# A change to a kernel

A Trainium2 kernel in Tile for eight cores. Each change is traced through the code before it is run; then its result is given, and at the end why.

## The inputs

From the reference program:

~~~python
D_MODEL = 2048
BATCH = 1
SEQ = 256
DEPTH = 2
S5_WIDTH = D_MODEL
S5_GROUP = 16
S5_GROUPS = S5_WIDTH // S5_GROUP
S5_STATE = 64
S5_DT_MIN = 1e-3
S5_DT_MAX = 1e-1
ATT_HEADS = 16
ATT_HEAD_DIM = D_MODEL // ATT_HEADS
Q_LORA = 512
KV_LORA = 512
IDX_HEADS = 16
IDX_DIM = 128
IDX_TOPK = 256
Q_BLOCK = 128
DSA_IN_WIDTH = Q_LORA + KV_LORA + IDX_DIM + IDX_HEADS
REL_BUCKETS = 32
REL_MAX_DIST = 128
MOE_GROUPS = 4
MOE_PER_GROUP = 8
MOE_EXPERTS = MOE_GROUPS * MOE_PER_GROUP
MOE_TOPK = 2
MOE_FF = 256
DN_ALPHA = (2 * DEPTH) ** 0.25
DN_BETA = (8 * DEPTH) ** -0.25
N_S5_LAYERS = (DEPTH + 1) // 2
N_DSA_LAYERS = DEPTH // 2
LN_EPS = 1e-5
RMS_EPS = 1e-6
kernel_name = "hybrid_s5_dsa_hmoe_deepnorm"
~~~

## The kernel

This version passes the check below. Parts that the changes do not touch are left out, as marked.

~~~python
import math
import numpy as np
import concourse.bass as bass
from concourse import mybir
F32 = mybir.dt.float32
F32R = mybir.dt.float32r
BF = mybir.dt.bfloat16
A = mybir.AluOpType
AF = mybir.ActivationFunctionType
X = mybir.AxisListType.X
G8 = [list(range(8))]
ALPHA = 4.0 ** 0.25
MAGIC = 12582912.0
BIG = 1.0e30
def input_shard_spec():
    c = ("core_a", "core_b", "hbm")
    return {
        "s5_w_in": (None, None, c),
        "s5_w_glu": (None, None, c),
        "s5_w_out": (None, None, c),
        "s5_a_re": (None, c, None),
        "s5_a_im": (None, c, None),
# ... lines 23 to 32 left out
    }
def _bucket_onehot():
    rel = np.maximum(255 + 112 - np.arange(624), 0)
    nf = np.maximum(rel, 1).astype(np.float32)
    large = 16 + (np.log(nf / np.float32(16)) / np.float32(math.log(8.0)) * np.float32(16)).astype(np.int32)
    large = np.minimum(large, 31)
    b = np.where(rel < 16, rel, large)
    oh = np.zeros((32, 624), np.float32)
    oh[b, np.arange(624)] = 1.0
    return oh
def _consts():
    p = np.arange(128)
    ident = (p[:, None] == p[None]).astype(np.float32)
    ltri = (p[:, None] < p[None]).astype(np.float32)
    ones = np.ones((128, 128), np.float32)
    rep = (p[:, None] == (p[None] % 32)).astype(np.float32)
    flip = (p[:, None] == (p // 16 * 16 + 15 - p % 16)[None]).astype(np.float32)
    bfc = np.concatenate([ident, ltri, ones, rep, flip], 1)
    msum = (p[:, None] % 16 == p[None] % 16).astype(np.float32)
    sel32 = (p[:, None] % 32 == np.arange(32)[None]).astype(np.float32)
    mhalf = np.full((128, 2), -0.5, np.float32)
    hsel = ((p // 32)[:, None] == np.arange(4)[None]).astype(np.float32)
    iot = np.tile(np.arange(256, dtype=np.float32), (128, 1))
    s = np.arange(256)
    spos = np.tile(((s % 32) // 16 * 128 + (s // 32) * 16 + s % 16).astype(np.float32), (128, 1))
    fc = np.concatenate([iot, ident, msum, sel32, hsel, spos, rep, mhalf], 1)
    q = np.arange(32)
    qpos = np.stack([(q // 16) * 128 + r * 16 + q % 16 for r in range(8)]).astype(np.float32)
    return bfc, fc, qpos
def _k(tc, ins, outs, dbg=None, stop=None):
    nc = tc.nc
    import ml_dtypes
    bfc_n, fc_n, qpos_n = _consts()
    bfc_d = nc.inline_tensor(bfc_n.astype(ml_dtypes.bfloat16), name="bfc")
    fc_d = nc.inline_tensor(fc_n, name="fc")
    qpos_d = nc.inline_tensor(qpos_n, name="qposc")
    pid = nc.sync.partition_id()
    def exch(*parts):
        with tc.collective(replica_groups=G8, shared_outs=[p[0] for p in parts], sems=len(parts)) as cc:
            incs = [
                cc.remote_dma_broadcast_einops(dst, src() if callable(src) else src, remote_sem=cc.sems[i], sizes={"p": 16} if "p)" in "".join(kw.values()) else None, **kw)
                for i, (dst, src, kw) in enumerate(parts)
            ]
            for i, p in enumerate(parts):
                cc.wait_inc(cc.sems[i], incs[i], acquire=[p[0]])
    cp = tc.sbuf_pool(name="const", bufs=1)
    cp_ = cp.__enter__()
# ... lines 80 to 84 left out
    KB = 1024
    serial = [0]
    class Region:
        def __init__(self, *ranges):
            self.free = [list(r) for r in ranges]
            self.known = {}
            serial[0] += 1
            self.id = serial[0]
        def tile(self, shape, dt, name, bufs=1):
            if name not in self.known:
                per = int(np.prod(shape[1:])) * mybir.dt.size(dt)
                per = (per + 127) // 128 * 128
                size = per * bufs
                for r in self.free:
                    if r[1] - r[0] >= size:
                        self.known[name] = r[0]
                        r[0] += size
                        break
                else:
                    raise ValueError(f"no room for {name}: {size} in {self.free}")
            nm = f"{name}_{self.id}"
            return mw_.tile(shape, dt, name=nm, tag=nm, offset=self.known[name], bufs=bufs)
    R_GU = (0, 64 * KB)
    R_DN = (64 * KB, 96 * KB)
    R_W1 = (96 * KB, 133 * KB)
    R_WO = (133 * KB, 141 * KB)
    R_AC = (141 * KB, 189 * KB + 512)
    def ps(shape, dt=F32):
        return pp_.tile(shape, dt, name="psb", tag="b")
    def hold(dst, src):
        nc.gpsimd.tensor_copy(dst, src)
    oh_d = nc.inline_tensor(_bucket_onehot().astype(ml_dtypes.bfloat16), name="ohc")
    bfc = cp_.tile([128, 640], BF, name="bfc")
    ident, ltri, ones, rep, flip = (bfc[:, i * 128 : (i + 1) * 128] for i in range(5))
    fc = cp_.tile([128, fc_n.shape[1]], F32, name="fc")
    iot, identf, msum = fc[:, 0:256], fc[:, 256:384], fc[:, 384:512]
    sel32 = fc[:, 512:544]
    hsel = fc[:, 544:548]
    spos = fc[:, 548:804]
    repf = fc[:, 804:932]
    mhalf = fc[:, 932:934]
    ohqp = {}
# ... lines 127 to 129 left out
    def load_late_consts(l):
        for nm in ("ln_mix_g", "ln_mix_b", "ln_ffn_g", "ln_ffn_b"):
            t = cp_.tile([128, 256], BF, name=f"{nm}{l}")
            src = ins[nm][l].rearrange("(r c) -> r c", r=8).unsqueeze(1).broadcast_to([8, 16, 256])
            nc.sync.dma_start(out=t[:], in_=src)
            lnw[nm, l] = t
        t = cp_.tile([128, 16, 36], BF, name=f"wr{l}")
        nc.sync.dma_start(out=t[:, :, 0:4], in_=ins["moe_w_group"][l].rearrange("(k p) e -> p k e", p=128))
        nc.sync.dma_start(out=t[:, :, 4:36], in_=ins["moe_w_expert"][l].rearrange("(k p) e -> p k e", p=128))
        wr[l] = t
        b = cp_.tile([32, 36], BF, name=f"rb{l}")
        nc.sync.dma_start(out=b[:, 0:4], in_=ins["moe_b_group"][l : l + 1, :].broadcast_to([32, 4]))
        nc.sync.dma_start(out=b[:, 4:36], in_=ins["moe_b_expert"][l : l + 1, :].broadcast_to([32, 32]))
        rb[l] = b
        if l == 1:
            qpos = cp_.tile([32, 1], F32, name="qpos")
            nc.sync.dma_start(out=qpos[:], in_=qpos_d[bass.ds(pid, 1), :].rearrange("a q -> q a"))
            oh = cp_.tile([32, 512], BF, name="oh")
            nc.sync.dma_start(out=oh[:], in_=oh_d[:, bass.ds(112 - pid * 16, 512)])
            ohqp["q"] = qpos
            ohqp["o"] = oh
    hown = cp_.tile([128, 2, 256], F32, name="hown")
    xown = cp_.tile([128, 2, 256], BF, name="xown")
    gu = []
    dn = []
    def load_gu(l, es, after=None):
        if len(gu) < 4 * (l + 1):
            rg = Region(R_GU) if l == 0 else Region((R_DN[0], R_W1[1]))
            gu.extend(rg.tile([128, 16, 2, 256], BF, name=f"gu{l}{e}") for e in range(4))
        for e in es:
            t = gu[l * 4 + e]
            if after is not None:
                hold(t[0:1, 0:16:8, :, 0], after)
            for n, nm in enumerate(("moe_w_gate", "moe_w_up")):
                for hf in range(2):
                    nc.sync.dma_start(
                        out=t[:, hf * 8 : hf * 8 + 8, n, :],
                        in_=ins[nm][l, e, hf * 1024 : hf * 1024 + 1024, :].rearrange("(k p) f -> p k f", p=128),
                    )
    def load_dn(l, es, after=None):
        if len(dn) < 4 * (l + 1):
            rd = Region(R_DN if l == 0 else R_GU)
            dn.extend(rd.tile([128, 2, 2048], BF, name=f"dn{l}{e}") for e in range(4))
        for e in es:
            t = dn[l * 4 + e]
            if after is not None:
                hold(t[0:1, :, 0], after)
            for hf in range(2):
                nc.sync.dma_start(out=t[:, hf, :], in_=ins["moe_w_down"][l, e, hf * 128 : hf * 128 + 128, :])
    def hilo(hi, lo, src, eng_hi=None, eng_lo=None):
        (eng_hi or nc.scalar.copy)(hi, src)
        (eng_lo or nc.vector).tensor_tensor(lo, src, hi, A.subtract)
    V = nc.vector
    GP = nc.gpsimd
# ... lines 184 to 186 left out
    prm = s5.tile([8, 3, 128], BF, name="prm")
    ldt = s5.tile([8, 2], BF, name="ldt")
    bri = s5.tile([128, 2, 8, 16], BF, name="bri")
    cri = s5.tile([128, 2, 2, 64], BF, name="cri")
    dsk = s5.tile([128, 2], BF, name="dsk")
    xrow = s5.tile([128, 2, 2048], BF, name="xrow")
    w5 = {"s5_w_in": s5.tile([128, 16, 256], BF, name="w_in")}
    Bm = s5.tile([128, 4, 2, 8, 2, 16], F32, name="Bm")
    Ck = s5.tile([128, 5, 2, 8, 2, 16], F32, name="Ck")
# ... lines 196 to 202 left out
    for n, nm in enumerate(("re", "im")):
# ... lines 204 to 210 left out
    for nm in ("s5_w_glu", "s5_w_out"):
        w5[nm] = ac5.tile([128, 16, 256], BF, name=nm)
    def load_w5(nm):
        for hf in range(2):
            nc.sync.dma_start(
                out=w5[nm][:, hf * 8 : hf * 8 + 8, :],
                in_=ins[nm][0, hf * 1024 : hf * 1024 + 1024, :].rearrange("(k p) c -> p k c", p=128),
            )
# ... lines 219 to 223 left out
    for n, nm in enumerate(("re", "im")):
# ... lines 225 to 235 left out
    sm = s5.tile([128, 16, 8], F32, name="sm")
# ... lines 237 to 242 left out
    rk = s5.tile([128, 4, 8], F32, name="rk")
    ang = s5.tile([128, 2, 4, 8], F32, name="ang")
    ang2 = s5.tile([128, 2, 4, 8], F32, name="ang2")
# ... lines 246 to 255 left out
    ap_ = s5.tile([128, 2, 4, 8], F32, name="ap_")
# ... lines 257 to 263 left out
    cf = s5.tile([128, 2, 4, 8], F32, name="cf")
# ... lines 265 to 269 left out
    V.tensor_tensor(t1, nr, aim, A.mult)
    V.tensor_tensor(t0, t0, t1, A.subtract)
    V.tensor_tensor(cf[:, 1, 3], t0, den, A.mult)
    ctm = s5.tile([128, 4, 3, 8], F32, name="ctm")
    kreb = cf[:, 0, 3].unsqueeze(1).broadcast_to([128, 3, 8])
    kimb = cf[:, 1, 3].unsqueeze(1).broadcast_to([128, 3, 8])
    V.tensor_tensor(ctm[:, 0], pre[:, 0:3], kreb, A.mult)
    V.tensor_tensor(ctm[:, 1], pim[:, 0:3], kimb, A.mult)
    V.tensor_tensor(ctm[:, 2], pre[:, 0:3], kimb, A.mult)
    V.tensor_tensor(ctm[:, 3], pim[:, 0:3], kreb, A.mult)
    for k in range(3):
        V.tensor_tensor(cf[:, 0, 2 - k], ctm[:, 0, k], ctm[:, 1, k], A.subtract)
        V.tensor_tensor(cf[:, 1, 2 - k], ctm[:, 2, k], ctm[:, 3, k], A.add)
    xT = s5.tile([128, 16, 256], BF, name="xT")
    for i in range(2):
        for hf in range(2):
            p_ = ps([128, 8, 128], BF)
            for k in range(8):
                kk = hf * 8 + k
                nc.tensor.transpose(p_[:, k, :], xrow[:, i, kk * 128 : kk * 128 + 128], ident)
            nc.scalar.copy(xT[:, hf * 8 : hf * 8 + 8, i * 128 : i * 128 + 128], p_[:])
    bq = s5.tile([128, 4, 4, 8, 16], F32, name="bq")
    def bb(n):
        return bri[:, n].unsqueeze(1).broadcast_to([128, 4, 8, 16])
    def cb(t, n, w=16):
        return t[:, n].unsqueeze(3).broadcast_to([128, 4, 8, w])
    V.tensor_tensor(bq[:, 0], bb(0), cb(cf, 0), A.mult)
    V.tensor_tensor(bq[:, 1], bb(1), cb(cf, 1), A.mult)
    for g in range(2):
        h_ = slice(g * 64, g * 64 + 64)
        V.tensor_tensor(Bm[h_, :, 0, :, g, :], bq[h_, 0], bq[h_, 1], A.subtract)
    V.tensor_tensor(bq[:, 2], bb(0), cb(cf, 1), A.mult)
    V.tensor_tensor(bq[:, 3], bb(1), cb(cf, 0), A.mult)
# ... lines 303 to 305 left out
    cdup = s5.tile([128, 2, 2, 2, 64], BF, name="cdup")
    for n in range(2):
        GP.tensor_copy(cdup[:, n], cri[:, n].unsqueeze(2).broadcast_to([128, 2, 2, 64]))
    pct = ps([128, 2, 2, 128], BF)
    for n in range(2):
        for T in range(2):
            nc.tensor.transpose(pct[:, n, T, :], cdup[:, n, T].rearrange("p a b -> p (a b)"), ident)
    cc_ = s5.tile([128, 2, 8, 16], F32, name="cc_")
# ... lines 314 to 319 left out
    tab = s5.tile([128, 2, 4, 2, 64], F32, name="tab")
    tmp = s5.tile([128, 2, 4, 2, 64], F32, name="tmp")
    dec = s5.tile([128, 4, 2, 64], F32, name="dec")
# ... lines 323 to 334 left out
    u = s5.tile([128, 2, 4, 64], F32, name="u")
    for T in range(2):
        p_ = ps([128, 256])
# ... lines 338 to 340 left out
    BT = s5.tile([128, 2, 4, 2, 128], F32, name="BT")
# ... lines 342 to 347 left out
    def late_params():
        cq = s5.tile([128, 2, 4, 8, 16], F32, name="cq")
        def cc4(n):
            return cc_[:, n].unsqueeze(1).broadcast_to([128, 4, 8, 16])
        GP.tensor_tensor(cq[:, 0], cc4(0), cb(ap_, 1), A.mult)
        GP.tensor_tensor(cq[:, 1], cc4(1), cb(ap_, 0), A.mult)
        for g in range(2):
            h_ = slice(g * 64, g * 64 + 64)
            GP.tensor_tensor(Ck[h_, 1:5, 0, :, g, :], cq[h_, 0], cq[h_, 1], A.subtract)
        cq = s5.tile([128, 2, 4, 8, 16], F32, name="cq")
        naim = s5.tile([128, 1, 4, 8], F32, name="naim")
        V.tensor_scalar(naim[:, 0], pim, -1.0, None, A.mult)
        GP.tensor_tensor(cq[:, 0], cc4(0), cb(naim, 0), A.mult)
        GP.tensor_tensor(cq[:, 1], cc4(1), cb(ap_, 1), A.mult)
        for g in range(2):
            h_ = slice(g * 64, g * 64 + 64)
            GP.tensor_tensor(Ck[h_, 1:5, 1, :, g, :], cq[h_, 0], cq[h_, 1], A.subtract)
        for T in range(2):
            pk = ps([128, 4, 32])
            for n in range(2):
                for jj in range(4):
                    r_ = slice(jj * 32, jj * 32 + 32)
                    nc.tensor.matmul(
                        pk[r_],
                        lhsT=Bm[:, 3, n, T * 4 + jj].rearrange("p g q -> p (g q)"),
                        rhs=Ck[:, 0:4, n, T * 4 + jj].rearrange("p k g q -> p k (g q)"),
                        start=n == 0,
                        stop=n == 1,
                        skip_group_check=True,
                    )
            nc.scalar.copy(Kb[:, T], pk[:])
    Kb = s5.tile([128, 2, 4, 32], F32, name="Kb")
# ... lines 380 to 385 left out
    ta = s5.tile([128, 4, 4, 2, 64], F32, name="ta")
    vv_ = s5.tile([128, 2, 4, 2, 64], F32, name="vv_")
    gg = s5.tile([128, 2, 4, 2, 64], F32, name="gg")
    hh_ = s5.tile([128, 2, 4, 2, 64], F32, name="hh_")
    GP.memset(hh_[:, :, :, :, 0:1], 0.0)
    for n in range(2):
        pbu = [ps([128, 2, 64]) for _ in range(4)]
# ... lines 393 to 396 left out
                    nc.tensor.matmul(pbu[jj][:, T, :], lhsT=BT[r_, T, s_, n, :], rhs=u[r_, T, s_, :], start=s_ == 0, stop=s_ == 3, skip_group_check=True)
        for jj in range(4):
            V.tensor_tensor(ta[:, n, jj], pbu[jj][:], tab[:, 1 - n, jj], A.mult)
            V.tensor_tensor(ta[:, 3 - n, jj], pbu[jj][:], tab[:, n, jj], A.mult)
    late_params()
    V.tensor_tensor(vv_[:, 0], ta[:, 0], ta[:, 1], A.add)
    GP.tensor_tensor(vv_[:, 1], ta[:, 2], ta[:, 3], A.subtract)
    df = dec[:].rearrange("p j t c -> p (j t c)")
    for n in range(2):
        V.tensor_tensor_scan(gg[:, n].rearrange("p j t c -> p (j t c)"), df, vv_[:, n].rearrange("p j t c -> p (j t c)"), 0.0, A.mult, A.add)
    g0, g1 = gg[:, 0], gg[:, 1]
    V.tensor_tensor(ta[:, 0], g0, tab[:, 1], A.mult)
    GP.tensor_tensor(ta[:, 2], g0, tab[:, 0], A.mult)
    V.tensor_tensor(ta[:, 1], g1, tab[:, 0], A.mult)
    V.tensor_tensor(ta[:, 3], g1, tab[:, 1], A.mult)
    def sh(t, n):
        return t[:, n].rearrange("p j t c -> p (j t) c")
    V.tensor_tensor(sh(hh_, 0)[:, :, 1:64], sh(ta, 0)[:, :, 0:63], sh(ta, 1)[:, :, 0:63], A.subtract)
    V.tensor_tensor(sh(hh_, 1)[:, :, 1:64], sh(ta, 2)[:, :, 0:63], sh(ta, 3)[:, :, 0:63], A.add)
    zf = ac5.tile([128, 2, 256], F32, name="zf")
    zb = [ac5.tile([128, 2, 256], BF, name=f"zb{T}") for T in range(2)]
    s5w = Region(R_W1)
    zall = [s5w.tile([128, 8, 2, 256], BF, name=f"zall{T}") for T in range(2)]
    zgb = [ac5.tile([128, 2, 256], BF, name=f"zgb{T}") for T in range(2)]
    zgall = [s5w.tile([128, 8, 2, 256], BF, name=f"zgall{T}") for T in range(2)]
    def xz(dst, src):
        return (dst[:].rearrange("p r b c -> p r (b c)"), src[:].rearrange("p b c -> p (b c)"), dict(repeat="R p f -> S p R f"))
    dskf = s5.tile([128, 2], F32, name="dskf")
    GP.tensor_copy(dskf[:], dsk[:])
    for T in range(2):
        py = ps([128, 4, 64])
# ... lines 428 to 436 left out
        y = s5.tile([128, 256], F32, name="y", bufs=2)
# ... lines 438 to 445 left out
    for T2, T in ((0, 0), (0, 1), (1, 0), (1, 1)):
        for R in range(8):
            nc.tensor.matmul(pg[T][:].rearrange("p a b -> p (a b)"), lhsT=w5["s5_w_glu"][:, R * 2 + T2, T * 128 : T * 128 + 128], rhs=zall[T2][:, R].rearrange("p a b -> p (a b)"), start=T2 + R == 0, stop=T2 + R == 8)
        if T2:
            sg = ac5.tile([128, 256], F32, name="sg", bufs=2)
            gl = ac5.tile([128, 256], F32, name="gl", bufs=2)
# ... lines 452 to 459 left out
    mixs = ac5.tile([128, 2, 256], F32, name="mixs")
    pm = [ps([128, 256]) for _ in range(2)]
    for T2, i in ((0, 0), (0, 1), (1, 0), (1, 1)):
# ... lines 463 to 465 left out
        if T2:
            (V.tensor_copy if i else nc.scalar.copy)(mixs[:, i, :], pm[i][:])
    vrecv = ac5.tile([128, 2, 256], F32, name="vrecv")
    exch((vrecv[:].rearrange("p a b -> p (a b)"), mixs[:].rearrange("p a b -> p (a b)"), dict(rearrange="r (S p) f -> S (r p) f")))
    load_dn(0, (0,), vrecv[0:1, 0, 0:2])
    def layer_norm(pool, add, base, g, b, out):
        v = pool.tile([128, 2, 256], F32, name="lnv")
        st = pool.tile([128, 4], F32, name="lnst")
        sq = pool.tile([128, 2, 256], F32, name="lnsq")
        for i in range(2):
            V.scalar_tensor_tensor(v[:, i, :], base[:, i, :], ALPHA, add[:, i, :], A.mult, A.add, accum_out=st[:, i : i + 1])
            nc.scalar.activation(sq[:, i, :], v[:, i, :], AF.Square, accum_out=st[:, 2 + i : 3 + i])
        pst = ps([128, 4])
        nc.tensor.matmul(pst[:], lhsT=msum, rhs=st[:], start=True, stop=True)
        mv = pool.tile([128, 4], F32, name="lnmv")
        V.tensor_scalar(mv[:], pst[:], 1.0 / 2048, None, A.mult)
        vv = pool.tile([128, 3, 2], F32, name="lnvv")
        V.tensor_tensor(vv[:, 0, :], mv[:, 0:2], mv[:, 0:2], A.mult)
        V.tensor_tensor(vv[:, 0, :], mv[:, 2:4], vv[:, 0, :], A.subtract)
        V.tensor_scalar(vv[:, 0, :], vv[:, 0, :], 1e-5, None, A.add)
        GP.tensor_tensor(vv[:, 1, :], vv[:, 0, :], mhalf, A.pow)
        V.scalar_tensor_tensor(vv[:, 2, :], mv[:, 0:2], -1.0, vv[:, 1, :], A.mult, A.mult)
        for i in range(2):
            if i:
                nc.scalar.activation(v[:, i, :], v[:, i, :], AF.Identity, bias=vv[:, 2, i : i + 1], scale=vv[:, 1, i : i + 1])
            else:
                V.tensor_scalar(v[:, i, :], v[:, i, :], vv[:, 1, i : i + 1], vv[:, 2, i : i + 1], A.mult, A.add)
            V.tensor_tensor(v[:, i, :], v[:, i, :], g[:], A.mult)
            V.tensor_tensor(out[:, i, :], v[:, i, :], b[:], A.add)
    layer_norm(Region((R_AC[0], R_AC[0] + 8 * KB)), vrecv[:], xown[:], lnw["ln_mix_g", 0], lnw["ln_mix_b", 0], hown[:])
    if dbg:
        dbg("h0", hown[:])
    def transpose_h(pool, hi_lo):
        hT = pool.tile([128, 2, 8, 2, 2, 16], BF, name="hT")
        p_ = ps([128, 2, 2, 8, 16])
        for half in range(2):
            for i in range(2):
                nc.tensor.transpose(
                    p_[:, half, i].rearrange("q r p -> q (r p)"), hown[:, i, half * 128 : half * 128 + 128], identf
                )
        for half in range(2):
            src = p_[:, half].rearrange("q i r p -> q r i p")
            nc.scalar.copy(hT[:, half, :, 0], src)
            if hi_lo:
                for i in range(2):
                    V.tensor_tensor(hT[:, half, :, 1, i, :], p_[:, half, i], hT[:, half, :, 0, i, :], A.subtract)
        return hT
    def moe(l, HL, loads_in_moe, loads_after_pass):
        m = Region((R_WO[0], R_AC[1] - (l == 0) * (4 * KB + 256)))
        hb = m.tile([128, 2, HL, 256], BF, name="hb")
        for i in range(2):
            nc.scalar.copy(hb[:, i, 0, :], hown[:, i, :])
            if HL == 2:
                V.tensor_tensor(hb[:, i, 1, :], hown[:, i, :], hb[:, i, 0, :], A.subtract)
        hall = m.tile([128, 8, 2, HL, 256], BF, name="hall")
        hT = transpose_h(m, True)
# ... lines 522 to 528 left out
        lg = m.tile([32, 36], F32, name="lg")
        V.tensor_tensor(lg[:], pl[:], rb[l][:], A.add)
        r1 = m.tile([32, 8], F32, name="r1")
        ge = m.tile([32, 4], F32, name="ge")
        V.tensor_reduce(r1[:, 0:1], lg[:, 0:4], X, A.max, negate=True)
        nc.scalar.activation(ge[:], lg[:, 0:4], AF.Exp, bias=r1[:, 0:1], accum_out=r1[:, 1:2])
        goh = m.tile([32, 4], F32, name="goh")
        V.tensor_scalar(goh[:], lg[:, 0:4], r1[:, 0:1], 0.0, A.add, A.is_equal)
        el = m.tile([32, 4, 8], F32, name="el")
        V.tensor_tensor(el[:], lg[:, 4:36].rearrange("q (g e) -> q g e", g=4), goh[:].unsqueeze(2).broadcast_to([32, 4, 8]), A.mult)
        es = m.tile([32, 8], F32, name="es")
        V.tensor_reduce(es[:], el[:].rearrange("q g e -> q e g"), X, A.add)
        t8 = m.tile([32, 8], F32, name="t8")
        V.max(t8[:], es[:])
        V.tensor_scalar(r1[:, 2:3], t8[:, 0:1], -1.0, None, A.mult)
        ex = m.tile([32, 8], F32, name="ex")
        nc.scalar.activation(ex[:], es[:], AF.Exp, bias=r1[:, 2:3])
        V.scalar_tensor_tensor(ex[:], es[:], t8[:, 1:2], ex[:], A.is_ge, A.mult, accum_out=r1[:, 3:4])
        V.tensor_tensor(r1[:, 4:5], r1[:, 1:2], r1[:, 3:4], A.mult)
        V.reciprocal(r1[:, 4:5], r1[:, 4:5])
        V.tensor_scalar(ex[:], ex[:], r1[:, 4:5], None, A.mult)
        gate = m.tile([32, 4, 8], F32, name="gate")
        V.tensor_tensor(gate[:], goh[:].unsqueeze(2).broadcast_to([32, 4, 8]), ex[:].unsqueeze(1).broadcast_to([32, 4, 8]), A.mult)
        G = m.tile([128, 2, 4], F32, name="G")
        exch(
            (hall[:].rearrange("p r a b c -> p r (a b c)"), hb[:].rearrange("p a b c -> p (a b c)"), dict(repeat="r (R p) f -> S (r p) R f")),
            (G[:], gate[:].rearrange("q g e -> q (g e)"), dict(rearrange="r (i p) (S e) -> S (r p) i e")),
        )
        loads_in_moe(hall)
        mk = m.tile([128, 2, 4], BF, name="mk")
        V.tensor_scalar(mk[:], G[:], 0.0, None, A.is_gt)
        pq = ps([128, 12])
        nc.tensor.matmul(pq[:, 0:4], lhsT=ltri, rhs=mk[:, 0, :], start=True, stop=True)
# ... lines 562 to 565 left out
        pm = m.tile([128, 2, 4], F32, name="pm")
        V.scalar_tensor_tensor(pm[:].rearrange("q a b -> q (a b)"), pq[:, 0:8], 1.0, mk[:].rearrange("q a b -> q (a b)"), A.add, A.mult)
        Gh = m.tile([128, 2, 2, 4], BF, name="Gh")
        V.tensor_copy(Gh[:, 0], G[:])
        V.tensor_tensor(Gh[:, 1], G[:], Gh[:, 0], A.subtract)
        PD = F32 if HL == 2 else BF
        part = [m.tile([128, 8, 256], PD, name=f"part{i}") for i in range(2)]
        def one_pass(first):
            P = m.tile([128, 2, 4, 32], BF, name="P")
# ... lines 575 to 580 left out
            xg = m.tile([128, 16, HL, 128], BF, name="xg")
# ... lines 582 to 597 left out
            gw = m.tile([128, 5], F32, name="gw")
# ... lines 599 to 602 left out
            PT = m.tile([128, 2, 128], BF, name="PT")
            V.tensor_copy(PT[:], pT[:])
            m.known["ws"] = m.known["hb"]
            def weights(tile, srcs):
                if first:
                    return tile
                t = m.tile([128, 2, 256], BF, name="ws", bufs=2 if HL == 2 else 1)
                for j, src in enumerate(srcs):
                    nc.sync.dma_start(out=t[:, j, :], in_=src)
                return t[:]
# ... lines 613 to 619 left out
            sl = m.tile([128, 2, 256], F32, name="sl")
# ... lines 621 to 627 left out
            hh = m.tile([128, HL, 2, 128], BF, name="hh")
# ... lines 629 to 632 left out
            yb = m.tile([128, HL, 2048], BF, name="yb")
# ... lines 634 to 659 left out
        cnt = m.tile([1, 1], mybir.dt.int32, name="cnt")
# ... lines 661 to 667 left out
        ac = m.tile([128, 2, 256], F32, name="ac")
        rcv = []
        for i in range(2):
            m.known[f"rcv{i}"] = m.known["hall"] + i * rsz
            m.known[f"a4{i}"] = m.known["xg"] + i * 4 * KB if HL == 2 else m.known["part0"] + i * 4 * KB
            rcv.append(m.tile([128, 8, 256], PD, name=f"rcv{i}"))
        exch(*((rcv[i][:], part[i][:], dict(rearrange="r (S p) R f -> S (R p) r f")) for i in range(2)))
        for i in range(2):
            a4 = m.tile([128, 4, 256], F32, name=f"a4{i}")
# ... lines 677 to 679 left out
        if dbg:
            dbg(f"m{l}", ac[:])
        layer_norm(Region((m.known["part0"], R_AC[1])) if HL == 2 else m, ac[:], hown[:], lnw["ln_ffn_g", l], lnw["ln_ffn_b", l], hown[:])
        if dbg:
            dbg(f"h{1 + 2 * l}", hown[:])
        if l == 0:
            pass
        else:
            ob = m.tile([128, 2, 256], BF, name="ob")
            m.known["oa"] = m.known["hall"]
            oa = m.tile([128, 2, 8, 256], BF, name="oa")
            for i in range(2):
                V.tensor_copy(ob[:, i], hown[:, i])
            exch(*((oa[:, i], ob[:, i], dict(repeat="r (R p) f -> S (r p) R f")) for i in range(2)))
            for i in range(2):
                nc.sync.dma_start(out=outs[0][0, i * 128 : i * 128 + 128, :].rearrange("p (r c) -> p r c", r=8), in_=oa[:, i])
    win = Region(R_W1).tile([128, 16, 1168], BF, name="win")
    rdq = Region(R_GU)
    wq = {nm: rdq.tile([128, 4, 2048], BF, name=nm) for nm in ("dsa_w_qidx", "dsa_w_uq")}
    wuk = rdq.tile([128, 16, 512], BF, name="wuk")
    wuv = rdq.tile([128, 4, 16, 128], BF, name="wuv")
    def load_q(nm, after=None):
        if after is not None:
            hold(wq[nm][0:1, :, 0], after)
        for q in range(4):
            nc.sync.dma_start(out=wq[nm][:, q, :], in_=ins[nm][0, q * 128 : q * 128 + 128, :])
    pz = Region((R_AC[1] - 4 * KB - 256, R_AC[1]))
    keep = {}
    def load_bias():
        nrm = pz.tile([32, 2, 512], BF, name="nrm")
        nc.sync.dma_start(out=nrm[:, 0, :], in_=ins["dsa_q_norm"][0:1, :].broadcast_to([32, 512]))
        nc.sync.dma_start(out=nrm[:, 1, :], in_=ins["dsa_kv_norm"][0:1, :].broadcast_to([32, 512]))
        rbt = cp_.tile([32, 16], BF, name="rbt")
        nc.sync.dma_start(out=rbt[:], in_=ins["rel_bias"][:, :])
        pbv = ps([16, 512])
        nc.tensor.matmul(pbv[:], lhsT=rbt[:], rhs=ohqp["o"][:], start=True, stop=True)
        bvs = cp_.tile([16, 512], BF, name="bvs")
        nc.scalar.copy(bvs[:], pbv[:])
        bvd = nc.dram_tensor("bvd", [16, 512], BF)
        nc.sync.dma_start(out=bvd[:, :], in_=bvs[:])
        bias = pz.tile([128, 4, 256], BF, name="bias")
        for i in range(2):
            for h4 in range(4):
                src = bass.AP(bvd[:, :].tensor, h4 * 512 + 240 - i * 128, [[1, 16], [2048, 4], [1, 256]])
                nc.sync.dma_start(out=bias[h4 * 32 + i * 16 : h4 * 32 + i * 16 + 16, :, :], in_=src)
        keep.update(nrm=nrm, bias=bias)
    def loads_moe0(hall):
        load_dn(0, (1, 2, 3), hall[0:1, 0, 0, 0, 0:2])
        hold(win[0:1, 0:16:2, 0], hall[0:1, 0, 0, 0, 0:8])
        for q in range(8):
            nc.sync.dma_start(out=win[:, q * 2 : q * 2 + 2, :], in_=ins["dsa_w_in"][0, q * 256 : q * 256 + 256, :].rearrange("(k p) c -> p k c", p=128))
        load_late_consts(1)
        load_bias()
    moe(0, 2, loads_moe0, lambda: load_q("dsa_w_qidx"))
    d = Region((R_AC[0], R_AC[1] - 4 * KB - 256))
    nrm, bias = keep["nrm"], keep["bias"]
    load_q("dsa_w_uq")
    for q in range(4):
        nc.sync.dma_start(out=wuv[:, q], in_=ins["dsa_w_uv"][0, :, q * 128 : q * 128 + 128, :].rearrange("h c d -> c h d"))
    for q in range(4):
        nc.sync.dma_start(out=wuk[:, q * 4 : q * 4 + 4, :], in_=ins["dsa_w_uk"][0, q * 4 : q * 4 + 4].rearrange("h d c -> d h c"))
    hT = transpose_h(d, True)
    pj = [ps([128, 512]) for _ in range(3)]
    cw = (512, 512, 144)
    for c in range(3):
        n = 0
        for s_ in range(4):
            for hl in range(2):
# ... lines 748 to 752 left out
    pjs = d.tile([128, 1168], F32, name="pjs")
    for c in range(3):
        (V.tensor_copy if c == 1 else nc.scalar.copy)(pjs[:, c * 512 : c * 512 + cw[c]], pj[c][:, 0 : cw[c]])
    pr_ = [ps([32, 512]) for _ in range(3)]
    for c in range(3):
        nc.tensor.matmul(pr_[c][:, 0 : cw[c]], lhsT=sel32, rhs=pjs[:, c * 512 : c * 512 + cw[c]], start=True, stop=True)
    cqk = d.tile([32, 1152], F32, name="cqk")
    wix = d.tile([32, 16], F32, name="wix")
    nc.scalar.copy(cqk[:, 1024:1152], pr_[2][:, 0:128])
    nc.scalar.mul(wix[:], pr_[2][:, 128:144], 0.25 * 128.0**-0.5)
    rs = d.tile([32, 8], F32, name="rs")
    sq = d.tile([32, 512], F32, name="rsq")
# ... lines 765 to 773 left out
    cT_ = d.tile([128, 9, 2, 32], BF, name="cTb")
    nc.scalar.copy(cT_[:, :, 0, :], pc[:])
    V.tensor_tensor(cT_[:, :, 1, :], pc[:], cT_[:, :, 0, :], A.subtract)
    kvT = d.tile([128, 8, 5, 2, 32], BF, name="kvT")
    kvb = d.tile([32, 512], BF, name="kvb")
    V.tensor_copy(kvb[:], cqk[:, 512:1024])
    kvs = d.tile([128, 2, 512], BF, name="kvs")
    exch(
        (kvT[:].rearrange("p r b h s -> p r (b h s)"), cT_[:, 4:9].rearrange("p b h s -> p (b h s)"), dict(repeat="R p f -> S p R f")),
        (kvs[:], kvb[:], dict(repeat="r (i p) c -> S (r p) i c")),
    )
    aft = kvT[0:1, 0, 0, 0, :]
    wo = Region(R_WO).tile([128, 16, 256], BF, name="wo")
    hold(wo[0:1, 0:16:8, 0], aft[:, 0:2])
    for q in range(2):
        nc.sync.dma_start(out=wo[:, q * 8 : q * 8 + 8, :], in_=ins["dsa_w_out"][0, q * 1024 : q * 1024 + 1024, :].rearrange("(k p) c -> p k c", p=128))
    load_gu(1, range(4), aft[:, 0:4].rearrange("p (a b) -> p a b", a=2))
    qT = {}
    qscale = {"dsa_w_qidx": 1.0, "dsa_w_uq": 128.0**-0.5}
    for nm in ("dsa_w_qidx", "dsa_w_uq"):
        qt = d.tile([128, 2, 16, 32], BF, name="qT_" + nm)
        pq = ps([128, 16, 32])
        for h in range(16):
            n = 0
            for k in range(4):
                for hl in range(2):
                    nc.tensor.matmul(pq[:, h], lhsT=wq[nm][:, k, h * 128 : h * 128 + 128], rhs=cT_[:, k, hl, :], start=n == 0, stop=n == 7)
                    n += 1
        nc.scalar.mul(qt[:, 0], pq[:], qscale[nm])
        V.scalar_tensor_tensor(qt[:, 1], pq[:], qscale[nm], qt[:, 0], A.mult, A.subtract)
        qT[nm] = qt
    load_dn(1, (0,))
    pw = ps([128, 16])
    nc.tensor.matmul(pw[:], lhsT=repf[0:32, :], rhs=wix[:], start=True, stop=True)
    wsel = d.tile([128, 4, 4], F32, name="wsel")
    V.tensor_tensor(wsel[:], pw[:].rearrange("p (t h) -> p t h", t=4), hsel.unsqueeze(1).broadcast_to([128, 4, 4]), A.mult)
    wst = d.tile([128, 4], F32, name="wst")
    V.tensor_reduce(wst[:], wsel[:], X, A.add)
    qi = qT["dsa_w_qidx"]
    pidx = ps([32, 256])
    passes = ((0, 0), (1, 0), (0, 1))
    for T in range(4):
        pi_ = ps([128, 8, 32])
        for n, (a_, b_) in enumerate(passes):
            nc.tensor.matmul(pi_[:], lhsT=qi[:, a_, T * 4 : T * 4 + 4, :].rearrange("p h q -> p (h q)"), rhs=kvT[:, :, 4, b_, :], start=n == 0, stop=n == 2)
        rl = d.tile([128, 256], F32, name="rl", bufs=2)
        V.tensor_scalar(rl[:], pi_[:].rearrange("p r s -> p (r s)"), 0.0, wst[:, T : T + 1], A.max, A.mult)
        nc.tensor.matmul(pidx[:], lhsT=sel32, rhs=rl[:], start=T == 0, stop=T == 3)
    cm = d.tile([32, 256], F32, name="cm")
    V.tensor_scalar(cm[:], spos[0:32, :], ohqp["q"][:], -BIG, A.is_gt, A.mult)
    wk = d.tile([32, 256], F32, name="wk")
    V.tensor_tensor(wk[:], pidx[:], cm[:], A.add)
    if dbg:
        dbg("idx", wk[:])
    m8 = d.tile([32, 8], F32, name="m8")
    wk2 = d.tile([32, 256], F32, name="wk2")
    cur, nxt = wk, wk2
    for r in range(8):
        V.max(m8[:], cur[:])
        V.match_replace(nxt[:], m8[:], cur[:], -3.0e38)
        cur, nxt = nxt, cur
    V.tensor_scalar(cur[:], cur[:], -2.0e38, -BIG, A.is_gt, A.mult)
    mkn = d.tile([32, 256], BF, name="mkn")
    V.tensor_tensor(mkn[:], cur[:], cm[:], A.add)
    qa = qT["dsa_w_uq"]
    qlT = d.tile([128, 4, 2, 16, 32], BF, name="qlT")
    for cc in range(4):
        pl_ = ps([128, 16, 32])
        for h in range(16):
            for hl in range(2):
                nc.tensor.matmul(pl_[:, h], lhsT=wuk[:, h, cc * 128 : cc * 128 + 128], rhs=qa[:, hl, h, :], start=hl == 0, stop=hl == 1)
        nc.scalar.copy(qlT[:, cc, 0], pl_[:])
        V.tensor_tensor(qlT[:, cc, 1], pl_[:], qlT[:, cc, 0], A.subtract)
    d.known.update(pT=d.known["pjs"], olT=d.known["cqk"], mx1=d.known["qT_dsa_w_qidx"], mT=d.known["qT_dsa_w_uq"], pe=d.known["rsq"], pb_=d.known["rl"], oT=d.known["kvb"])
    dl = Region((R_GU[0] + 32 * KB, R_GU[0] + 48 * KB))
    pT = d.tile([128, 2, 4, 128], BF, name="pT")
    mx = d.tile([128, 3, 4], F32, name="mx")
    plg = [ps([128, 8, 32]) for _ in range(4)]
    for T in range(4):
        n = 0
        for cc in range(4):
            for a_, b_ in passes:
                nc.tensor.matmul(plg[T][:], lhsT=qlT[:, cc, a_, T * 4 : T * 4 + 4, :].rearrange("p h q -> p (h q)"), rhs=kvT[:, :, cc, b_, :], start=n == 0, stop=False)
                n += 1
        nc.tensor.matmul(plg[T][:].rearrange("p r (i s) -> p r i s", i=2), lhsT=flip, rhs=bias[:, T, :].rearrange("p (i r s) -> p r i s", i=2, r=8), start=False, stop=False)
    for T in range(4):
        flat = plg[T][:].rearrange("p r s -> p (r s)")
        nc.tensor.matmul(flat, lhsT=rep[0:32, :], rhs=mkn[:], start=False, stop=True)
        V.tensor_reduce(mx[:, 0, T : T + 1], flat, X, A.max, negate=True)
        pe = d.tile([128, 256], F32, name="pe", bufs=2)
        nc.scalar.activation(pe[:], flat, AF.Exp, bias=mx[:, 0, T : T + 1], accum_out=mx[:, 1, T : T + 1])
        V.reciprocal(mx[:, 2, T : T + 1], mx[:, 1, T : T + 1])
        pb_ = d.tile([128, 256], BF, name="pb_", bufs=2)
        V.tensor_scalar(pb_[:].rearrange("p (i r s) -> p r i s", r=8, i=2), pe[:].rearrange("p (r i s) -> p r i s", r=8, i=2), mx[:, 2, T : T + 1], None, A.mult)
        pt_ = ps([128, 2, 128], BF)
        for i in range(2):
            nc.tensor.transpose(pt_[:, i, :], pb_[:, i * 128 : i * 128 + 128], ident)
        nc.scalar.copy(pT[:, :, T, :], pt_[:])
    olT = d.tile([128, 4, 512], BF, name="olT")
    for cc in range(4):
        po_ = ps([128, 512])
        for i in range(2):
            nc.tensor.matmul(po_[:], lhsT=kvs[:, i, cc * 128 : cc * 128 + 128], rhs=pT[:, i].rearrange("p t q -> p (t q)"), start=i == 0, stop=i == 1)
        (V.tensor_copy if cc % 2 else nc.scalar.copy)(olT[:, cc, :], po_[:])
    po_ = ps([128, 16, 32])
    for h in range(16):
        for cc in range(4):
            nc.tensor.matmul(po_[:, h, :], lhsT=wuv[:, cc, h, :], rhs=olT[:, cc, h * 32 : h * 32 + 32], start=cc == 0, stop=cc == 3)
    oT = d.tile([128, 16, 32], BF, name="oT")
    V.tensor_copy(oT[:], po_[:])
    oall = dl.tile([128, 8, 16, 2, 16], BF, name="oall")
    exch((oall[:].rearrange("p r h i q -> p r (h i q)"), oT[:].rearrange("p h q -> p (h q)"), dict(repeat="R p f -> S p R f")))
    load_dn(1, (1, 2), oall[0:1, 0, 0, 0, 0:2])
    mx1 = d.tile([128, 2, 256], F32, name="mx1")
    mT = d.tile([128, 2, 2, 8, 16], F32, name="mT")
# ... lines 889 to 893 left out
    for i in range(2):
        pm_ = ps([128, 2, 128])
        for c in range(2):
            nc.tensor.transpose(pm_[:, c, :], mT[:, c, i].rearrange("p r q -> p (r q)"), identf)
        nc.scalar.copy(mx1[:, i, :], pm_[:].rearrange("p a b -> p (a b)"))
    vr1 = dl.tile([128, 2, 256], F32, name="vr1")
    exch((vr1[:].rearrange("p a b -> p (a b)"), mx1[:].rearrange("p a b -> p (a b)"), dict(rearrange="r (S p) f -> S (r p) f")))
# ... lines 901 to 907 left out
    for p in reversed(pools):
        p.__exit__(None, None, None)
def kernel(tc, ins, outs):
    _k(tc, ins, outs)
~~~

## The check

Each version is built for the chip and then run in the instruction-level simulator with its race detector on. The run must end, and the outputs must be finite and agree with the reference within bounds. A version can fail by a data race, a semaphore race, a deadlock, NaN or inf, wrong values, a read of memory that it has not written, or a refusal by the build. The simulator fills memory that was never written with NaN and refuses most reads of bytes that still belong to an earlier tile. Tile gives a tile its slot at its first write; tiles of one tag take their slots in the order in which the code first writes them, while other ready work may be reordered; a deadlock over slots is found when the kernel is built. The race detector takes semaphore waits and drains, with what follows from them, as order. Queue order serves between TensorE's matmuls and transposes, except in the row-tile case below; on another engine it does not order a compute instruction's write after an earlier compute instruction's read, whatever the distance. It also counts as data races, when nothing orders them, two engines on one PSUM bank and 32-partition quadrant, reads included; two matmuls from different row tiles of one tiling mode into one bank and quadrant; and two Pool instructions in which different Q7 cores both read or both write the same 16 partitions, the cores being counted from each operand's start partition. A wait on an engine's compute instruction covers its earlier compute instructions. Most reads of SBUF or PSUM bytes last written under another tensor's name are refused, padding included.

## Change 1, to the kernel above

~~~diff
--- before.py
+++ after.py
@@ -48,7 +48,7 @@
     rep = (p[:, None] == (p[None] % 32)).astype(np.float32)
     flip = (p[:, None] == (p // 16 * 16 + 15 - p % 16)[None]).astype(np.float32)
     bfc = np.concatenate([ident, ltri, ones, rep, flip], 1)
-    msum = (p[:, None] % 16 == p[None] % 16).astype(np.float32)
+    msum = (p[:, None] % 16 == p[None] % 16).astype(np.float32) / 2048
     sel32 = (p[:, None] % 32 == np.arange(32)[None]).astype(np.float32)
     mhalf = np.full((128, 2), -0.5, np.float32)
     hsel = ((p // 32)[:, None] == np.arange(4)[None]).astype(np.float32)
@@ -146,7 +146,9 @@
             nc.sync.dma_start(out=qpos[:], in_=qpos_d[bass.ds(pid, 1), :].rearrange("a q -> q a"))
             oh = cp_.tile([32, 512], BF, name="oh")
             nc.sync.dma_start(out=oh[:], in_=oh_d[:, bass.ds(112 - pid * 16, 512)])
-            ohqp["q"] = qpos
+            cm = cp_.tile([32, 256], F32, name="cm")
+            V.tensor_scalar(cm[:], spos[0:32, :], qpos[:], -BIG, A.is_gt, A.mult)
+            ohqp["cm"] = cm
             ohqp["o"] = oh
     hown = cp_.tile([128, 2, 256], F32, name="hown")
     xown = cp_.tile([128, 2, 256], BF, name="xown")
@@ -287,7 +289,7 @@
             for k in range(8):
                 kk = hf * 8 + k
                 nc.tensor.transpose(p_[:, k, :], xrow[:, i, kk * 128 : kk * 128 + 128], ident)
-            nc.scalar.copy(xT[:, hf * 8 : hf * 8 + 8, i * 128 : i * 128 + 128], p_[:])
+            (nc.scalar.copy if i else V.tensor_copy)(xT[:, hf * 8 : hf * 8 + 8, i * 128 : i * 128 + 128], p_[:])
     bq = s5.tile([128, 4, 4, 8, 16], F32, name="bq")
     def bb(n):
         return bri[:, n].unsqueeze(1).broadcast_to([128, 4, 8, 16])
@@ -400,7 +402,7 @@
             V.tensor_tensor(ta[:, 3 - n, jj], pbu[jj][:], tab[:, n, jj], A.mult)
     late_params()
     V.tensor_tensor(vv_[:, 0], ta[:, 0], ta[:, 1], A.add)
-    GP.tensor_tensor(vv_[:, 1], ta[:, 2], ta[:, 3], A.subtract)
+    V.tensor_tensor(vv_[:, 1], ta[:, 2], ta[:, 3], A.subtract)
     df = dec[:].rearrange("p j t c -> p (j t c)")
     for n in range(2):
         V.tensor_tensor_scan(gg[:, n].rearrange("p j t c -> p (j t c)"), df, vv_[:, n].rearrange("p j t c -> p (j t c)"), 0.0, A.mult, A.add)
@@ -477,21 +479,17 @@
             nc.scalar.activation(sq[:, i, :], v[:, i, :], AF.Square, accum_out=st[:, 2 + i : 3 + i])
         pst = ps([128, 4])
         nc.tensor.matmul(pst[:], lhsT=msum, rhs=st[:], start=True, stop=True)
-        mv = pool.tile([128, 4], F32, name="lnmv")
-        V.tensor_scalar(mv[:], pst[:], 1.0 / 2048, None, A.mult)
-        vv = pool.tile([128, 3, 2], F32, name="lnvv")
-        V.tensor_tensor(vv[:, 0, :], mv[:, 0:2], mv[:, 0:2], A.mult)
-        V.tensor_tensor(vv[:, 0, :], mv[:, 2:4], vv[:, 0, :], A.subtract)
-        V.tensor_scalar(vv[:, 0, :], vv[:, 0, :], 1e-5, None, A.add)
+        vv = pool.tile([128, 4, 2], F32, name="lnvv")
+        V.tensor_copy(vv[:, 3, :], pst[:, 0:2])
+        V.scalar_tensor_tensor(vv[:, 0, :], pst[:, 0:2], -1.0, vv[:, 3, :], A.mult, A.mult)
+        V.scalar_tensor_tensor(vv[:, 0, :], pst[:, 2:4], 1e-5, vv[:, 0, :], A.add, A.add)
         GP.tensor_tensor(vv[:, 1, :], vv[:, 0, :], mhalf, A.pow)
-        V.scalar_tensor_tensor(vv[:, 2, :], mv[:, 0:2], -1.0, vv[:, 1, :], A.mult, A.mult)
+        V.scalar_tensor_tensor(vv[:, 2, :], vv[:, 3, :], -1.0, vv[:, 1, :], A.mult, A.mult)
         for i in range(2):
-            if i:
-                nc.scalar.activation(v[:, i, :], v[:, i, :], AF.Identity, bias=vv[:, 2, i : i + 1], scale=vv[:, 1, i : i + 1])
-            else:
-                V.tensor_scalar(v[:, i, :], v[:, i, :], vv[:, 1, i : i + 1], vv[:, 2, i : i + 1], A.mult, A.add)
-            V.tensor_tensor(v[:, i, :], v[:, i, :], g[:], A.mult)
-            V.tensor_tensor(out[:, i, :], v[:, i, :], b[:], A.add)
+            V.scalar_tensor_tensor(v[:, i, :], v[:, i, :], vv[:, 1, i : i + 1], g[:], A.mult, A.mult)
+            GP.scalar_tensor_tensor(sq[:, i, :], g[:], vv[:, 2, i : i + 1], b[:], A.mult, A.add)
+        for i in range(2):
+            V.tensor_tensor(out[:, i, :], v[:, i, :], sq[:, i, :], A.add)
     layer_norm(Region((R_AC[0], R_AC[0] + 8 * KB)), vrecv[:], xown[:], lnw["ln_mix_g", 0], lnw["ln_mix_b", 0], hown[:])
     if dbg:
         dbg("h0", hown[:])
@@ -533,26 +531,23 @@
         V.tensor_reduce(r1[:, 0:1], lg[:, 0:4], X, A.max, negate=True)
         nc.scalar.activation(ge[:], lg[:, 0:4], AF.Exp, bias=r1[:, 0:1], accum_out=r1[:, 1:2])
         goh = m.tile([32, 4], F32, name="goh")
-        V.tensor_scalar(goh[:], lg[:, 0:4], r1[:, 0:1], 0.0, A.add, A.is_equal)
-        el = m.tile([32, 4, 8], F32, name="el")
-        V.tensor_tensor(el[:], lg[:, 4:36].rearrange("q (g e) -> q g e", g=4), goh[:].unsqueeze(2).broadcast_to([32, 4, 8]), A.mult)
-        es = m.tile([32, 8], F32, name="es")
-        V.tensor_reduce(es[:], el[:].rearrange("q g e -> q e g"), X, A.add)
+        V.tensor_scalar(goh[:], lg[:, 0:4], r1[:, 0:1], 0.0, A.add, A.is_lt)
+        el = m.tile([32, 32], F32, name="el")
+        V.scalar_tensor_tensor(
+            el[:].rearrange("q (g e) -> q g e", g=4), goh[:].unsqueeze(2).broadcast_to([32, 4, 8]), -BIG, lg[:, 4:36].rearrange("q (g e) -> q g e", g=4), A.mult, A.add
+        )
         t8 = m.tile([32, 8], F32, name="t8")
-        V.max(t8[:], es[:])
+        V.max(t8[:], el[:])
         V.tensor_scalar(r1[:, 2:3], t8[:, 0:1], -1.0, None, A.mult)
-        ex = m.tile([32, 8], F32, name="ex")
-        nc.scalar.activation(ex[:], es[:], AF.Exp, bias=r1[:, 2:3])
-        V.scalar_tensor_tensor(ex[:], es[:], t8[:, 1:2], ex[:], A.is_ge, A.mult, accum_out=r1[:, 3:4])
-        V.tensor_tensor(r1[:, 4:5], r1[:, 1:2], r1[:, 3:4], A.mult)
-        V.reciprocal(r1[:, 4:5], r1[:, 4:5])
-        V.tensor_scalar(ex[:], ex[:], r1[:, 4:5], None, A.mult)
-        gate = m.tile([32, 4, 8], F32, name="gate")
-        V.tensor_tensor(gate[:], goh[:].unsqueeze(2).broadcast_to([32, 4, 8]), ex[:].unsqueeze(1).broadcast_to([32, 4, 8]), A.mult)
+        ex = m.tile([32, 32], F32, name="ex")
+        nc.scalar.activation(ex[:], el[:], AF.Exp, bias=r1[:, 2:3])
+        V.scalar_tensor_tensor(ex[:], el[:], t8[:, 1:2], ex[:], A.is_ge, A.mult, accum_out=r1[:, 3:4])
+        gate = m.tile([32, 32], F32, name="gate")
+        V.tensor_scalar(gate[:], ex[:], r1[:, 3:4], r1[:, 1:2], A.divide, A.divide)
         G = m.tile([128, 2, 4], F32, name="G")
         exch(
             (hall[:].rearrange("p r a b c -> p r (a b c)"), hb[:].rearrange("p a b c -> p (a b c)"), dict(repeat="r (R p) f -> S (r p) R f")),
-            (G[:], gate[:].rearrange("q g e -> q (g e)"), dict(rearrange="r (i p) (S e) -> S (r p) i e")),
+            (G[:], gate[:], dict(rearrange="r (i p) (S e) -> S (r p) i e")),
         )
         loads_in_moe(hall)
         mk = m.tile([128, 2, 4], BF, name="mk")
@@ -697,7 +692,7 @@
     rdq = Region(R_GU)
     wq = {nm: rdq.tile([128, 4, 2048], BF, name=nm) for nm in ("dsa_w_qidx", "dsa_w_uq")}
     wuk = rdq.tile([128, 16, 512], BF, name="wuk")
-    wuv = rdq.tile([128, 4, 16, 128], BF, name="wuv")
+    wuv = rdq.tile([128, 16, 4, 128], BF, name="wuv")
     def load_q(nm, after=None):
         if after is not None:
             hold(wq[nm][0:1, :, 0], after)
@@ -729,15 +724,15 @@
         for q in range(8):
             nc.sync.dma_start(out=win[:, q * 2 : q * 2 + 2, :], in_=ins["dsa_w_in"][0, q * 256 : q * 256 + 256, :].rearrange("(k p) c -> p k c", p=128))
         load_late_consts(1)
-        load_bias()
     moe(0, 2, loads_moe0, lambda: load_q("dsa_w_qidx"))
     d = Region((R_AC[0], R_AC[1] - 4 * KB - 256))
-    nrm, bias = keep["nrm"], keep["bias"]
     load_q("dsa_w_uq")
     for q in range(4):
-        nc.sync.dma_start(out=wuv[:, q], in_=ins["dsa_w_uv"][0, :, q * 128 : q * 128 + 128, :].rearrange("h c d -> c h d"))
+        nc.sync.dma_start(out=wuv[:, q * 4 : q * 4 + 4], in_=ins["dsa_w_uv"][0, q * 4 : q * 4 + 4].rearrange("h (p c) d -> p h c d", c=4))
     for q in range(4):
         nc.sync.dma_start(out=wuk[:, q * 4 : q * 4 + 4, :], in_=ins["dsa_w_uk"][0, q * 4 : q * 4 + 4].rearrange("h d c -> d h c"))
+    load_bias()
+    nrm, bias = keep["nrm"], keep["bias"]
     hT = transpose_h(d, True)
     pj = [ps([128, 512]) for _ in range(3)]
     cw = (512, 512, 144)
@@ -790,7 +785,7 @@
     load_gu(1, range(4), aft[:, 0:4].rearrange("p (a b) -> p a b", a=2))
     qT = {}
     qscale = {"dsa_w_qidx": 1.0, "dsa_w_uq": 128.0**-0.5}
-    for nm in ("dsa_w_qidx", "dsa_w_uq"):
+    def query(nm):
         qt = d.tile([128, 2, 16, 32], BF, name="qT_" + nm)
         pq = ps([128, 16, 32])
         for h in range(16):
@@ -802,7 +797,7 @@
         nc.scalar.mul(qt[:, 0], pq[:], qscale[nm])
         V.scalar_tensor_tensor(qt[:, 1], pq[:], qscale[nm], qt[:, 0], A.mult, A.subtract)
         qT[nm] = qt
-    load_dn(1, (0,))
+    query("dsa_w_qidx")
     pw = ps([128, 16])
     nc.tensor.matmul(pw[:], lhsT=repf[0:32, :], rhs=wix[:], start=True, stop=True)
     wsel = d.tile([128, 4, 4], F32, name="wsel")
@@ -819,12 +814,13 @@
         rl = d.tile([128, 256], F32, name="rl", bufs=2)
         V.tensor_scalar(rl[:], pi_[:].rearrange("p r s -> p (r s)"), 0.0, wst[:, T : T + 1], A.max, A.mult)
         nc.tensor.matmul(pidx[:], lhsT=sel32, rhs=rl[:], start=T == 0, stop=T == 3)
-    cm = d.tile([32, 256], F32, name="cm")
-    V.tensor_scalar(cm[:], spos[0:32, :], ohqp["q"][:], -BIG, A.is_gt, A.mult)
+    cm = ohqp["cm"]
     wk = d.tile([32, 256], F32, name="wk")
     V.tensor_tensor(wk[:], pidx[:], cm[:], A.add)
     if dbg:
         dbg("idx", wk[:])
+    query("dsa_w_uq")
+    load_dn(1, (0,))
     m8 = d.tile([32, 8], F32, name="m8")
     wk2 = d.tile([32, 256], F32, name="wk2")
     cur, nxt = wk, wk2
@@ -873,12 +869,12 @@
     for cc in range(4):
         po_ = ps([128, 512])
         for i in range(2):
-            nc.tensor.matmul(po_[:], lhsT=kvs[:, i, cc * 128 : cc * 128 + 128], rhs=pT[:, i].rearrange("p t q -> p (t q)"), start=i == 0, stop=i == 1)
+            nc.tensor.matmul(po_[:], lhsT=kvs[:, i, cc:512:4], rhs=pT[:, i].rearrange("p t q -> p (t q)"), start=i == 0, stop=i == 1)
         (V.tensor_copy if cc % 2 else nc.scalar.copy)(olT[:, cc, :], po_[:])
     po_ = ps([128, 16, 32])
     for h in range(16):
         for cc in range(4):
-            nc.tensor.matmul(po_[:, h, :], lhsT=wuv[:, cc, h, :], rhs=olT[:, cc, h * 32 : h * 32 + 32], start=cc == 0, stop=cc == 3)
+            nc.tensor.matmul(po_[:, h, :], lhsT=wuv[:, h, cc, :], rhs=olT[:, cc, h * 32 : h * 32 + 32], start=cc == 0, stop=cc == 3)
     oT = d.tile([128, 16, 32], BF, name="oT")
     V.tensor_copy(oT[:], po_[:])
     oall = dl.tile([128, 8, 16, 2, 16], BF, name="oall")
~~~

### Trace

1. The diff, hunk by hunk.
 - `msum` is divided by 2048 inside `fc`.
 - `cm`, [32,256] F32, moves from `d` to `cp_`, and `ohqp["q"]` becomes `ohqp["cm"]`.
 - Two of the four `xT` evacuations move to VectorE, and the `vv_[:, 1]` subtract moves from Pool to VectorE.
 - `layer_norm`: `lnmv` goes, `lnvv` becomes [128,4,2], and the affine part is split between VectorE and Pool, reusing `sq`.
 - Router: `goh` is inverted; `el`, `ex` and `gate` are [32,32]; `es` goes; two divides are used.
 - `wuv` becomes [128,16,4,128] with a new DMA, a strided `kvs` operand and a new matmul index.
 - `load_bias()` moves after `moe(0, ...)`.
 - The query loop becomes `query(nm)`; the second call and `load_dn(1, (0,))` come after `wk`.

2. `msum` scale. 1/2048 is a power of two, so the F32 constant is exact and `pst` now holds means. The printed reader is `lhsT=msum` in `layer_norm`, whose old `1.0 / 2048` is removed with it. The other columns of `fc` keep their places. No printed line uses `msum` unscaled.

3. LayerNorm algebra. `vv[:, 3]` = mean. `vv[:, 0]` = (mean·−1)·mean, then (E[x²] + 1e-5) + that, which is var + eps. `vv[:, 1]` is its power −0.5. `vv[:, 2]` = −mean·rstd. Then v becomes v·rstd·g, `sq` becomes g·(−mean·rstd) + b, and their sum is the old result.
 Do the new operands break a PSUM rule? The Trainium skill's PSUM page allows VectorE one tensor input from PSUM. Each of the two `scalar_tensor_tensor` lines has only `pst` there, the other input being `vv` in SBUF. The direct copy of the mean into `vv[:, 3]` is what avoids two PSUM inputs. Closed.

4. `sq` reuse. ScalarE writes `sq` with Square; Pool later overwrites `sq[:, i, :]`, and VectorE reads it in the last loop. Tile orders these, since all are accesses to one tile. Pool's operands are `g`, `b` (BF), `vv` and `sq`, all in SBUF and all starting at partition 0 over 128 partitions, so core k touches the same 16 partitions in each instruction. The preceding Pool `pow` has that layout too. In the second layer norm `base` and `out` are both `hown`; `v` was made from `base` earlier and Tile keeps the WAR. Space: `lnvv` is 32 bytes, padded to 128 as before, and `lnmv` is gone. The Trainium skill does not list this Pool form either way; its arithmetic is elementwise with a per-partition scalar, and no operand is in PSUM.

5. `cm` in the constant pool. Who writes it before its reads? `load_late_consts(1)` loads `qpos`, then VectorE writes `cm` from `spos[0:32, :]` and `qpos[:]`, both at partition 0. `V` is bound before that call from `loads_moe0`; the branch needs `l == 1`. The readers are `wk` and `mkn`, much later, and `cm` does not alias anything in `mw_`.
 Does VectorE waiting on `qpos` form a cycle? Ahead of that DMA on the sync queue are `dn` and `win` loads, held on `hall`, and the new constant loads. These need finished S5 tiles and the exchange, not VectorE work after `cm`. No cycle.

6. Space for `cm`, since the total is near the limit. Printed constants at 128-byte padding: bfc 1280, fc 934·4 = 3736 → 3840, eight norms 4096, two `wr` 2304, two `rb` 256, `qpos` 128, `oh` 1024, `hown` 2048, `xown` 1024, `rbt` 128, `bvs` 1024: 17152. The regions end at 189·1024 + 512 = 194048. Sum 211200; with 1024 more, 212224. The SBUF page gives about 208 KiB, so about 600 bytes remain. Lines 80–84 and 127–129 are left out and could hold another constant; the printed sum fits.

7. `xT` copy and `vv_`. `p_` is [128,8,128] BF, 2048 bytes, one bank. For i=0 VectorE reads it after eight transposes, for i=1 ScalarE does; Tile orders each bank. `vv_[:, 1]` is SBUF in and out. Closed.

8. Router. `r1[:, 0:1]` is minus the group maximum, so `lg + r1 < 0` gives 0 for the winning group and 1 for the others. `el` = goh·(−1e30) + lg: a winning entry is −0 + lg = lg exactly; a losing one is about −1e30.
 Is a NaN or inf possible? Exp of −1e30 − max is 0, and −1e30 is finite in F32. `V.max` over 32 values finds the winning group's eight, so `t8[:, 1:2]` is the second expert. `is_ge` zeroes all others, and `r1[:, 3:4]` is at least 1, the best expert's exp(0). `r1[:, 1:2]` is also at least 1. The divisors are safe, and both pointer scalars are F32. ex/r3/r1 equals the old product with the reciprocal. Losers are 0, so `mk` with `is_gt` is unchanged. Column order is g·8+e, as the old rearrange gave, so `(S e)` is the same.

9. `wuv`. Trip q=0 fills `wuv[:, 0:4]`, [128,4,4,128], from [4,512,128] viewed as p,h,c,d with row 4p+c; q=3 fills heads 12–15. Inner c,d is one contiguous run on both sides. `kvs[:, i, cc:512:4]` has 128 columns: cc=0 gives 0,4,…,508; cc=3 gives 3,7,…,511. So `olT[p, cc]` holds latent 4p+cc, and `wuv[:, h, cc, :]` row p is latent 4p+cc. The sum over p and cc covers 512 latents once. The `wuk` path keeps blocks of 128 with `kvT` and does not meet this permutation. Step 4 is a legal element step along the partition.

10. `load_bias` moved. Are `nrm` and `bias` read before being written? The call precedes `keep[...]`, and their printed later use follows. `pz` is 4352 bytes at the end of R_AC for 4096 used; `moe(0)` excludes it and `d` ends where it starts. The layer-norm region starting at `part0` nominally reaches it, but its about 4.3 KiB of tiles fit in the 8 KiB `part0`. `pbv` needs `rbt` and `oh`; the `load_q`, `wuv` and `wuk` DMAs now ahead on sync need only R_GU's old weights to finish, which `moe(0)` does without `bias`.

11. `query`. Are any aliases upset? `d.known.update` comes after both calls, so the names `qT_dsa_w_qidx` and `qT_dsa_w_uq` exist, each 2048 bytes, fitting `mx1` and `mT`. `qT["dsa_w_uq"]` is first read as `qa`, after the call. The second `pq` takes one bank, and `pidx` is already read by `wk` in code order. `load_dn(1, (0,))` writes 0–8 KiB of R_GU, inside the 16 KiB of `dsa_w_qidx`, whose matmuls come earlier. `d` loses `cm`, so it shrinks.

12. Weighing: no step leaves a fault. The closest places are the about 600 bytes of step 6 and the legality of Pool's `scalar_tensor_tensor` and the double divide at build time. The riskiest new access is the strided `kvs[:, i, cc:512:4]` with the regrouped `wuv`, closed by `"h (p c) d -> p h c d"`, which gives the same 4p+c order. The forecast is a pass.

Verdict before the run: it passes the check (chance of passing: 83 in 100).

### Result

The version was refused by the build.

~~~text
ValueError: I-786: Engine Pool is invalid for TensorScalarPtr instruction. Must be DVE. A scalar_tensor_tensor runs only on the Vector engine (DVE), and the compiler refuses the program. Use nc.vector.scalar_tensor_tensor
~~~

## Trying a fix

The message refuses a TensorScalarPtr instruction on engine Pool and names scalar_tensor_tensor, which only VectorE runs. Change 1 adds one such line, in layer_norm: `GP.scalar_tensor_tensor(sq[:, i, :], g[:], vv[:, 2, i : i + 1], b[:], A.mult, A.add)`. Step 4 judged the form by its operands and arithmetic, and step 12 left its legality open; the build settles it. No order of events is involved, since nothing ran. A repair can form g·(−mean·rstd) + b on an engine that has the instruction. VectorE has it and already runs the same form on `v` one line above. Changing only the engine keeps the fused affine, the reuse of `sq` and the final add. No other printed line calls this form on Pool: the remaining printed GP lines are tensor_tensor, tensor_copy and memset.

~~~diff
--- before.py
+++ after.py
@@ -488,5 +488,5 @@
         for i in range(2):
             V.scalar_tensor_tensor(v[:, i, :], v[:, i, :], vv[:, 1, i : i + 1], g[:], A.mult, A.mult)
-            GP.scalar_tensor_tensor(sq[:, i, :], g[:], vv[:, 2, i : i + 1], b[:], A.mult, A.add)
+            V.scalar_tensor_tensor(sq[:, i, :], g[:], vv[:, 2, i : i + 1], b[:], A.mult, A.add)
         for i in range(2):
             V.tensor_tensor(out[:, i, :], v[:, i, :], sq[:, i, :], A.add)
~~~

The refused instruction now goes to VectorE with the same operands, all in SBUF from partition 0. Tile orders the overwrite of `sq` after ScalarE's Square, and no tile or byte is added. The risk is a second fault that the refusal hid: the double A.divide with two pointer scalars in the router, the about 600 bytes left for constants, or the moved `load_bias`. None shows a fault by reading, so a pass is likely. Chance of passing: 80 in 100.

The patched version stopped with an error in the simulator.

~~~text
concourse.bass_interp.WorkerFailure: Worker process crashed during simulation: 2 (exit code 1), 3 (exit code 1), 4 (exit code 1), 5 (exit code 1), 6 (exit code 1), 7 (exit code 1)
Worker 2 raised NotImplementedError: DVE TensorScalarPtr wait:S[DVE_88]>=118 out=[dt.float32@gate_10_863_set:[[32, 32], [1, 32]]] in=[dt.float32@ex_10_860_set:[[32, 32], [1, 32]], dt.float32@r1_10_849_set+3:[[8, 32], [1, 1]], dt.float32@r1_10_849_set+1:[[8, 32], [1, 1]]] op0=AluOpType.divide reverse0=False op1=AluOpType.divide reverse1=False apply_transpose=False is_tensor_scalar_addr=False is_scalar_tensor_tensor=False is_tensor_tensor_scan=False negate_second_output=False  update:S[DVE_88]++1 layer=timed_kernel: divide, divide has no VectorE implementation on trn2 (neuron-cc rejects it); use [cut]
(The other workers' errors are in this exception's `raised`, and on stderr.)
~~~

### A second try, on top of the first

The first fault is gone: the build passes, and a second fault that the refusal hid now shows. Worker 2's text, cut after "use", refuses a VectorE TensorScalarPtr with op0 and op1 both divide. Its output is `gate`, its input `ex`, each 32 by 32, and its scalars are `r1` at +3 and +1. That is change 1's `V.tensor_scalar(gate[:], ex[:], r1[:, 3:4], r1[:, 1:2], A.divide, A.divide)`. The pair has no VectorE implementation on trn2. Step 8 checked its arithmetic, not the engine's support. A repair must form ex/(r3·r1) with supported operations. The kernel before the change did so: product into `r1[:, 4:5]`, `V.reciprocal`, one multiply. Restoring those three on the 32-wide tiles keeps the masked router and writes `gate` directly. No other printed line divides.

~~~diff
--- before.py
+++ after.py
@@ -544,5 +544,7 @@
         V.scalar_tensor_tensor(ex[:], el[:], t8[:, 1:2], ex[:], A.is_ge, A.mult, accum_out=r1[:, 3:4])
         gate = m.tile([32, 32], F32, name="gate")
-        V.tensor_scalar(gate[:], ex[:], r1[:, 3:4], r1[:, 1:2], A.divide, A.divide)
+        V.tensor_tensor(r1[:, 4:5], r1[:, 1:2], r1[:, 3:4], A.mult)
+        V.reciprocal(r1[:, 4:5], r1[:, 4:5])
+        V.tensor_scalar(gate[:], ex[:], r1[:, 4:5], None, A.mult)
         G = m.tile([128, 2, 4], F32, name="G")
         exch(
~~~

The three operations are forms that the passing kernel ran, and `r1` has eight columns with column 4 otherwise unused in the printed lines, so no space is added. Both factors are at least 1, which keeps the reciprocal finite, and losing experts stay 0. The simulator stopped in the router, so everything later is still unrun: the regrouped `wuv`, the moved `load_bias`, the later `query`. Their reading found no fault, so a pass is likely. Chance of passing: 85 in 100.

The patched version passed the check.

The pass confirms that both patches together cure the two refusals, and that the parts left unrun before meet the check; the patched version was not run on a chip. It gives up Pool's share of the affine part and the fused double divide. The second try's "No other printed line divides" holds only for engine instructions: `msum` is divided by 2048 in NumPy. No further place in the printed code needs mending.

## Why change 1 failed

Two rules decide the case, and both come from the messages. The form `scalar_tensor_tensor` exists on the Vector engine only, wherever its operands lie. A VectorE `tensor_scalar` with divide in both places has no implementation on trn2, and its message adds that neuron-cc rejects it. The second fault was hidden because the first one ended the build.

The code before the change kept clear of both. In `layer_norm` it left only the `A.pow` step, a `tensor_tensor`, to Pool, and in the router it formed the gates with a product, `V.reciprocal` and multiplies.

On a chip. The build refuses this version, so no program exists and nothing reaches a chip.

The trace in hindsight. Step 4 met the first deciding line. It rested on no rule that allows this form on Pool, and let elementwise arithmetic and SBUF operands stand for legality. Step 8 met the second and asked whether "The divisors are safe", whether the pointer scalars are F32 and whether the quotient equals the old product, not whether VectorE can run the pair. Step 12 named both as build risks, yet its "no step leaves a fault" is false, and it forecast a pass.

The printed code gave a warning for each. Every printed `scalar_tensor_tensor` of the first kernel is issued on `V`, while Pool gets `tensor_tensor`, `tensor_copy` and `memset`. No printed line of the first kernel uses `A.divide`; it takes `V.reciprocal` and multiplies. Both added lines are thus forms without a precedent there.

The first try's forecast named the double divide among the risks, but "None shows a fault by reading" took the missing precedent too lightly. The space sum of step 6, the strided `kvs` operand that step 12 called the riskiest access, and the moved `load_bias` brought no fault: the patched version keeps all of them and passes.

To carry over. When a change moves arithmetic to another engine or fuses it, check that the exact instruction form and pair of operations exist on that engine: right arithmetic and operands in SBUF do not show it. Treat a form with no precedent in the passing kernel as open, and remember that one refusal may hide another.
